# A change to a kernel

A Trainium2 kernel in raw Bass. Each change is traced through the code before it is run; then its result is given, and at the end why.

## The inputs

From the reference program:

~~~python
D_MODEL = 1024
BATCH = 1
SEQ = 512
DEPTH = 1
DEC_BATCH = 8
DEC_SEQ = 1
PAST_LEN = 256
PAGE_SIZE = 128
MIX_WIDTH = D_MODEL
SB_WIDTH = MIX_WIDTH // 2
SSM_WIDTH = MIX_WIDTH - SB_WIDTH
SB_HEAD_DIM = 64
SB_HEADS = SB_WIDTH // SB_HEAD_DIM
SB_BIAS_LO = -7.0
SB_BIAS_HI = -4.0
SSM_GROUP = 16
SSM_GROUPS = SSM_WIDTH // SSM_GROUP
SSM_STATE = 64
IN_WIDTH = 3 * SB_WIDTH + SSM_WIDTH
MEM_TOKENS = 256
MEM_HEADS = 4
MEM_HEAD_DIM = D_MODEL // MEM_HEADS
D_FF = ((8 * D_MODEL // 3 + 127) // 128) * 128
CONV_W = 3
BLOCK_Q = 128
EPS = 1e-6
DT_MIN = 1e-3
DT_MAX = 1e-1
kernel_name = "hymba_s5_stickbreaking_memxattn_convffn_step"
~~~

The reference program's inputs, by name, type and shape:

~~~text
x_prompt: float32 [1, 512, 1024]
x_sample: float32 [8, 1, 1024]
cache_sb_k: float32 [1, 20, 128, 8, 64]
cache_sb_v: float32 [1, 20, 128, 8, 64]
page_table: int32 [8, 2]
state_ssm_re: float32 [1, 8, 32, 64]
state_ssm_im: float32 [1, 8, 32, 64]
state_conv: float32 [1, 8, 2, 2816]
cache_mem_k: float32 [1, 8, 256, 4, 256]
cache_mem_v: float32 [1, 8, 256, 4, 256]
mem_prompt: float32 [1, 256, 1024]
g_mix: float32 [1, 1024]
w_in: float32 [1, 1024, 2048]
sb_bias: float32 [1, 8]
lam_re: float32 [1, 32, 64]
lam_im: float32 [1, 32, 64]
log_dt: float32 [1, 32]
b_re: float32 [1, 32, 64, 16]
b_im: float32 [1, 32, 64, 16]
c_re: float32 [1, 32, 16, 64]
c_im: float32 [1, 32, 16, 64]
d_skip: float32 [1, 512]
w_glu: float32 [1, 512, 512]
b_glu: float32 [1, 512]
g_sb_out: float32 [1, 512]
g_ssm_out: float32 [1, 512]
w_out: float32 [1, 1024, 1024]
g_mem_q: float32 [1, 1024]
g_mem_kv: float32 [1, 1024]
w_mq: float32 [1, 1024, 1024]
w_mk: float32 [1, 1024, 1024]
w_mv: float32 [1, 1024, 1024]
w_mo: float32 [1, 1024, 1024]
g_ffn: float32 [1, 1024]
w_gate: float32 [1, 1024, 2816]
w_up: float32 [1, 1024, 2816]
conv_w: float32 [1, 3, 2816]
conv_b: float32 [1, 2816]
w_down: float32 [1, 2816, 1024]
g_final: float32 [1024]
~~~

## The kernel

This version passes the check below. Parts that the changes do not touch are left out, as marked.

~~~python
from contextlib import ExitStack, contextmanager
import numpy as np
import concourse.bass as bass
from concourse import mybir
F32 = mybir.dt.float32
F32R = mybir.dt.float32r
I32 = mybir.dt.int32
ALU = mybir.AluOpType
ACT = mybir.ActivationFunctionType
AX = mybir.AxisListType
P = 128
D = 1024
KT = D // P
TP = 512
NS = 8
T = TP + NS
HALF = T // 2
EPS = 1e-6
SBW = 512
AT = SBW // P
# ... lines 21 to 28 left out
MH = 4
LANE = 32
# ... lines 31 to 33 left out
N_U, N_Q, N_K, N_V, N_MK, N_MV, N_OUT, N_MQ, N_MO, N_GU, N_DOWN, N_END = (
# ... lines 35 to 38 left out
_widths = dict(g_mix=8, g_mem_q=8, g_mem_kv=8, g_ffn=8, g_final=8, g_sb=4, g_ssm=4, b_glu=4,
# ... lines 40 to 55 left out
class Order:
    def __init__(self, eng, sem):
        self.eng, self.sem, self.count = eng, sem, 0
# ... lines 59 to 63 left out
    def loop(self, turns, per_turn):
        start = self.count
        with self.eng.Fori(0, turns) as i:
# ... lines 67 to 69 left out
def build(nc, xT, memT, wblk, cols_d, bc_d, dskip_d, consts_d, pages_d, kpool, vpool, kmem, vmem,
# ... lines 71 to 74 left out
    def sem(name):
        return ctx.enter_context(nc.semaphore(name))
    def sbuf(where, name, shape, dt=F32):
        return where.enter_context(nc.sbuf_tensor(name, shape, dt))
    with ctx:
# ... lines 80 to 82 left out
        x = sbuf(ctx, "x", [P, KT, T])
        h_hi = sbuf(ctx, "h_hi", [P, KT, T], F32R)
        h_lo = sbuf(ctx, "h_lo", [P, KT, T], F32R)
        consts = sbuf(ctx, "consts", [P, 4, P])
        ident, ntri, nones, ones = (consts[:, i, :] for i in range(4))
        cols = sbuf(ctx, "cols", [P, NCOL])
        rinv = sbuf(ctx, "rinv", [P, T])
# ... lines 90 to 98 left out
        qT = sbuf(sbctx, "qT", [P, AT, T])
        kT = sbuf(sbctx, "kT", [P, AT, T])
# ... lines 101 to 104 left out
        def cube(t, at_, a, b):
            return t[:, at_:at_ + a * b].rearrange("p (a b) -> p a b", a=a)
# ... lines 107 to 130 left out
        yT = cube(near, 5632, AT, T)
        mv = cube(far, 0, 2, D)
        mkT = cube(keys, 0, KT, MT)
        memx = mv.rearrange("p a (b t) -> p (a b) t", t=MT)
        osb = qT
        m_hi = sbuf(midctx, "m_hi", [P, KT, MT], F32R)
        m_lo = sbuf(midctx, "m_lo", [P, KT, MT], F32R)
        kpg = sbuf(midctx, "kpg", [P, 4, SBW])
        vpg = sbuf(midctx, "vpg", [P, 4, SBW])
        qdz = sbuf(midctx, "qdz", [P, AT, NS * LANE])
# ... lines 141 to 144 left out
        qm = cube(near, 0, KT, T)
        prob = near[:, 4160:6208].rearrange("p (h q t) -> p h q t", h=2, q=4)
        probT = cube(near, 6208, 2, TP)
        drow = near[:, 7232:7488]
        stat = near[:, 7488:7512].rearrange("p (h s q) -> p h s q", h=2, s=3)
        dstat = near[:, 7512:7516]
        kmd = sbuf(xctx, "kmd", [P, 3, KT * MT])
        vmd = sbuf(xctx, "vmd", [P, 2, 2 * D])
# ... lines 153 to 164 left out
        pj = ctx.enter_context(nc.psum_tensor("pj", [P, 4, 512], F32))
        aux = ctx.enter_context(nc.psum_tensor("aux", [P, 4, 512], F32))
# ... lines 167 to 172 left out
        raw_loaded = [sem(f"raw_loaded{i}") for i in range(4)]
        kpg_loaded = [sem(f"kpg_loaded{i}") for i in range(8)]
        vpg_loaded = [sem(f"vpg_loaded{i}") for i in range(8)]
        kmd_loaded = [sem(f"kmd_loaded{i}") for i in range(3)]
        vmd_loaded = [sem(f"vmd_loaded{i}") for i in range(2)]
        kv_stored = sem("kv_stored")
        stored = sem("stored")
        hi_done = sem("hi_done")
        lo_done = sem("lo_done")
        block_done = sem("block_done")
# ... lines 183 to 188 stand in the diff
        e_angle = sem("e_angle")
        e_done = sem("e_done")
        u_turned = sem("u_turned")
        rc_done = sem("rc_done")
        rc_copied = sem("rc_copied")
        y_read = sem("y_read")
        dskip_loaded = sem("dskip_loaded")
        acc_added = sem("acc_added")
        stats_done = sem("stats_done")
        root_done = sem("root_done")
# ... lines 199 to 264 left out
        o_lo = sem("o_lo")
# ... lines 266 to 275 left out
        do_turned = sem("do_turned")
        do_hi = sem("do_hi")
        do_lo = sem("do_lo")
# ... lines 279 to 289 left out
        def halves(ap):
            return ap.rearrange("p (a t) -> p a t", a=2)
        def slot(e):
            return pj[:, 2 * (e % 2):2 * (e % 2) + 2, 0:HALF]
# ... lines 294 to 296 left out
        def bank_of(h):
            return aux if h % 2 == 0 else pj
# ... lines 299 to 315 left out
        o_bank = aux[:, 3, :]
        def y_bank(a):
            return (aux, pj)[a % 2][:, 3, :]
        block = ctx.enter_context(nc.Block())
        @block.sync
        def _(sp_eng):
# ... lines 322 to 326 left out
            def load_blocks(first, last):
                with eng.Fori(0, (last - first) // 4) as i:
# ... lines 329 to 351 left out
            eng.wait_ge(evacuated, 16)
# ... lines 353 to 391 left out
            eng.wait_ge(evacuated, N_OUT + 2)
            eng.dma_start(mk_out, mkT).then_inc(stored, 16)
            eng.dma_start(mv_out, mv).then_inc(stored, 16)
            eng.wait_ge(block_done, N_OUT)
            eng.wait_ge(h_split, 16)
# ... lines 397 to 414 left out
            for kt in range(KT):
# ... lines 416 to 420 left out
        def _(pool):
# ... lines 422 to 430 left out
            nc.gpsimd.affine_select(out=never[:, :], in_=never[:, :], compare_op=ALU.is_gt, fill=-1e30, base=0,
# ... lines 432 to 456 left out
            pool.wait_ge(evacuated, 8)
# ... lines 458 to 462 left out
            with pool.Fori(0, (N_END - 18) // 4) as i:
# ... lines 464 to 466 left out
        def _(pe):
            def three(parts, first, last):
                for out, s_hi, s_lo, m_hi_, m_lo_ in parts:
                    pe.matmul(out, s_hi, m_hi_, start=first, stop=False)
                    pe.matmul(out, s_hi, m_lo_, start=False, stop=False)
                    ins = pe.matmul(out, s_lo, m_hi_, start=False, stop=last)
                return ins
            def wide_three(out, stationary, moving, first, last):
                pe.matmul(out, stationary[0], moving[0], start=first, stop=False, skip_group_check=True)
                pe.matmul(out, stationary[0], moving[1], start=False, stop=False, skip_group_check=True)
                return pe.matmul(out, stationary[1], moving[0], start=False, stop=last, skip_group_check=True)
            def weight(n, kt, width=P):
                return (w_hi[:, n % 2, kt * width:(kt + 1) * width], w_lo[:, n % 2, kt * width:(kt + 1) * width])
            def ready(n, e, i=0):
# ... lines 481 to 494 stand in the diff
                for b, w in enumerate(widths):
                    ins = pe.matmul(aux[:, bank + b, 0:w], ones, acc[:, at_:at_ + w], start=True, stop=True)
                    at_ += w
                return ins
            ready(0, 0)
            for kt in range(KT):
                pe.wait_ge(h_split, kt + 1)
                hi, lo = weight(0, kt)
                ins = three([(slot(0)[:, a, :], hi, lo, halves(h_hi[:, kt, :])[:, a, :],
                              halves(h_lo[:, kt, :])[:, a, :]) for a in range(2)], kt == 0, kt == KT - 1)
                if kt == KT - 1:
                    ins.then_inc(block_done, 1)
# ... lines 507 to 509 left out
                for a in range(2):
                    ins = pe.matmul(aux[:, a, 0:HALF], ones, halves((sq, acc)[kt % 2][:, :])[:, a, :],
                                    start=(kt == 0), stop=(kt == KT - 1))
                ins.then_inc(x_summed, 1)
            for n in range(1, 6):
                project(n, n)
            def turn_channels():
                pe.wait_ge(evacuated, 4)
                pe.wait_ge(root_done, 1)
                for a in range(AT):
                    for q in range(4):
                        moving = uT[:, a, 0:TP].rearrange("p (c j) -> p j c", j=CH)
                        for j in range(CH):
                            ins = pe.matmul(aux[GP * j:GP * (j + 1), a, P * q:P * (q + 1)],
                                            ident[:, GP * q:GP * (q + 1)], moving[:, j, :],
                                            start=(q == 0), stop=(q == 3), skip_group_check=True)
                    ins.then_inc(u_turned, 1)
            def turn_weights(g):
# ... lines 528 to 530 left out
                for r in range(4):
                    ins = pe.transpose(aux[:, g % 4, P * r:P * (r + 1)],
                                       wt[:, 4 * b + r].rearrange("p j g -> p (j g)"), ident)
                ins.then_inc(wt_turned, 1)
            turn_channels()
            project(6, 6)
            pe.wait_ge(u2_act, 1)
            pe.wait_ge(root_done, 1)
            for i in range(4):
                pe.matmul(aux[:, 3, i:i + 1], rinv[:, P * i:P * (i + 1)], ident[:, 0:1], start=True, stop=True)
            pe.matmul(aux[0:NS, 3, 4:5], rinv[:, TP:T], ident[:, 0:1], start=True, stop=True).then_inc(rc_done, 1)
# ... lines 542 to 546 left out
            project(7, 7)
# ... lines 548 to 550 left out
            for k in range(PAIRS):
                out = aux[:, 3, GP * k:GP * (k + 1)]
# ... lines 553 to 555 left out
            def chunk_states(b):
# ... lines 557 to 560 left out
                for part, w2 in enumerate((w2re, w2im)):
                    for r in range(4):
                        k = 4 * b + r
                        ins = pe.matmul(aux[:, 2 * (b % 2) + part, P * r:P * (r + 1)], w2[:, k, :], u2[:, k, :],
                                        start=True, stop=True)
                ins.then_inc(v_done, 1)
            for n in range(N_K, N_V):
                project(n, n)
                chunk_states(n - N_K)
            for n in range(N_V, N_MK):
                pair, part = divmod(n - N_V, 2)
                ready(n, N_V + pair)
                if n == N_V:
                    pe.wait_ge(v_read, 3)
                for tt in range(4):
                    bank = 2 * (pair % 2) + tt // 2
                    for j in range(4):
                        kt = 4 * part + j
                        hi, lo = weight(n, j, 2 * P)
                        h = (h_hi[:, kt, P * tt:P * (tt + 1)], h_lo[:, kt, P * tt:P * (tt + 1)])
                        wide_three(pj[:, bank, 2 * P * (tt % 2):2 * P * (tt % 2 + 1)], h, (hi, lo),
                                   kt == 0 and tt % 2 == 0, kt == KT - 1)
                for j in range(4):
                    kt = 4 * part + j
                    ins = wide_three(aux[0:NS, 1, 2 * P * pair:2 * P * (pair + 1)],
                                     (h_hi[:, kt, TP:T], h_lo[:, kt, TP:T]), weight(n, j, 2 * P),
                                     kt == 0 and pair == 0, kt == KT - 1)
                ins.then_inc(block_done, 1)
                if n == N_V:
                    for p_, w2 in enumerate((w2re, w2im)):
                        for k in range(PAIRS):
                            ins = pe.matmul(aux[:, 0, P * p_ + NS * k:P * p_ + NS * (k + 1)], w2[:, k, :],
                                            u_last[:, k, :], start=True, stop=True)
                    ins.then_inc(vs_done, 1)
            def group(q):
                return slice(GP * q, GP * (q + 1))
            def ssm_out_prompt(a):
# ... lines 598 to 604 left out
                for i in range(CH):
                    for q in range(4):
                        k = 4 * a + q
                        pe.matmul(bank[group(q), P * i:P * (i + 1)], mt[:, k, group(i)], u2[:, k, :],
                                  start=(i == 0), stop=False, skip_group_check=True)
                    for term in range(2):
                        for q in range(4):
                            k = 4 * a + q
                            stationary, moving = ((qre[:, k, i, :], ere), (qim[:, k, i, :], eim))[term]
                            ins = pe.matmul(bank[group(q), P * i + 1:P * (i + 1)], stationary,
# ... lines 615 to 617 left out
            def ssm_out_samples():
                pe.wait_ge(y_read, AT)
                for a in range(AT):
                    for term in range(3):
                        for q in range(4):
# ... lines 623 to 625 left out
                            ins = pe.matmul(pj[group(q), 3, NS * a:NS * (a + 1)], stationary, moving,
# ... lines 627 to 629 left out
            def scores(h):
                pair, r0 = h // 2, DH * (h % 2)
                if h == 0:
                    pe.wait_ge(evacuated, 12)
# ... lines 634 to 636 left out
                if h == 1:
                    pe.wait_ge(evacuated, 16)
# ... lines 639 to 644 left out
                for i in range(4):
                    ins = pe.matmul(at(h, i, P * i)[:, 0:P], ident, never[:, :], start=False, stop=(i == 3),
# ... lines 647 to 666 left out
            def decode_scores(n):
                b, t = n // PAGES, n % PAGES
                pe.wait_ge(kpg_loaded[n % 8], 16 * (n // 8 + 1))
                for pair in range(AT):
                    at_ = LANE * b + 14 - 2 * b
                    ins = pe.matmul(pj[LANE * pair:LANE * (pair + 1), 3, P * t:P * (t + 1)],
                                    qdz[:, pair, at_:at_ + LANE], key_slot(n)[:, P * pair:P * (pair + 1)],
                                    start=(n == 0), stop=(n == NS * PAGES - 1), skip_group_check=True)
                ins.then_inc(dscore_pg, 1)
            def decode_values(g):
# ... lines 677 to 680 left out
                for s in range(4):
                    flat = az[:, t].rearrange("p b w -> p (b w)")
                    at_ = LANE * (4 * c + s) + 8 - 8 * c
                    ins = pe.matmul(aux[LANE * s:LANE * (s + 1), 1, :], flat[:, at_:at_ + LANE],
# ... lines 685 to 687 left out
            def turn_decode():
                pe.wait_ge(dq_copied, 1)
                pe.wait_ge(a_exp, HEADS - 1)
                for t in range(PAGES):
                    ins = pe.transpose(aux[:, 1, P * t:P * (t + 1)], dq[:, P * t:P * (t + 1)], ident)
                ins.then_inc(dq_turned, 1)
            def cumulate_decode():
                pe.wait_ge(dsp_ready, 1)
                W = NS * HEADS
                for t, ones_ in ((0, ntri), (1, nones)):
                    pe.matmul(aux[:, 0, 2 * P:2 * P + W], ones_, dz[:, 1, W * t:W * (t + 1)], start=(t == 0),
                              stop=(t == 1))
                pe.matmul(aux[:, 0, 2 * P + W:2 * P + 2 * W], ntri, dz[:, 1, W:2 * W], start=True, stop=True).then_inc(
                    dcum_done, 1)
            def memory_sums():
                pe.wait_ge(acc_added, 4)
                pe.wait_ge(y_read, AT + 1)
                pe.matmul(pj[:, 3, 0:MT], ones, acc[:, 0:MT], start=True, stop=False)
                pe.matmul(pj[:, 3, 0:MT], ones, acc[:, MT:2 * MT], start=False, stop=True).then_inc(stats_done, 1)
# ... lines 707 to 731 left out
            def memory_keys(m):
                n, e = MK_AT[m], MK_SLOT[m]
                ready(n, e)
                for kt in range(KT):
                    if m == 0:
                        pe.wait_ge(m_split, kt + 1)
                    hi, lo = weight(n, kt)
                    ins = three([(slot(e)[:, 0, 0:MT], hi, lo, m_hi[:, kt, :], m_lo[:, kt, :])],
                                kt == 0, kt == KT - 1)
                ins.then_inc(block_done, 1)
            def gate_columns(g):
                n = GLU_AT[g]
                pe.wait_ge(lo_done, n + 1)
                for j in range(2):
                    e = GLU_SLOT[2 * g + j]
                    pe.wait_ge(evacuated, e - 1)
                    for kt in range(AT):
                        if g + j == 0:
                            pe.wait_ge(y_split, kt + 1)
                        hi, lo = (w[:, j * P:(j + 1) * P] for w in weight(n, kt, 2 * P))
                        ins = three([(slot(e)[:, a, :], hi, lo, halves(h_hi[:, AT + kt, :])[:, a, :],
                                      halves(h_lo[:, AT + kt, :])[:, a, :]) for a in range(2)],
                                    kt == 0, kt == AT - 1)
                ins.then_inc(block_done, 1)
# ... lines 756 to 777 left out
            for pair in range(AT):
                ins = pe.matmul(aux[:, 1, NS * pair:NS * (pair + 1)], dmask[:, P * pair:P * (pair + 1)],
                                sel[:, :, 0:2].rearrange("p s c -> p c s"), start=True, stop=True)
            ins.then_inc(dx_done, 1)
            for pair in range(4):
                pe.wait_ge(evacuated, N_MV + (1, 2, 4, 6)[pair])
                for part in range(2):
                    n = N_MV + 2 * pair + part
                    pe.wait_ge(lo_done, n + 1)
                    for tt in range(2):
                        for j in range(4):
                            kt = 4 * part + j
                            m = (m_hi[:, kt, P * tt:P * (tt + 1)], m_lo[:, kt, P * tt:P * (tt + 1)])
                            ins = wide_three(pj[:, 2 * (pair % 2), 2 * P * tt:2 * P * (tt + 1)], m,
                                             weight(n, j, 2 * P), kt == 0 and tt == 0, kt == KT - 1)
                    ins.then_inc(block_done, 1)
                if pair == 0:
# ... lines 795 to 810 stand in the diff
                    pe.wait_ge(root_done, 5)
                if h >= 2:
                    pe.wait_ge(p_exp, 4 * (h - 1))
                for qt in range(4):
                    for dd in range(2):
                        ins = pe.matmul(aux[:, 2 * (h % 2) + qt // 2, MT * (qt % 2):MT * (qt % 2 + 1)],
                                        qm[:, 2 * h + dd, P * qt:P * (qt + 1)], mkT[:, 2 * h + dd, :],
                                        start=(dd == 0), stop=(dd == 1))
                ins.then_inc(s_done, 1)
            def lane(h):
                return slice(LANE * h, LANE * (h + 1))
            def window(f, b):
                at_ = LANE * b + NS - 1 - b
                return qz[f // 4][:, f % 4, at_:at_ + LANE]
            def decode_keys(b):
                pe.wait_ge(kmd_loaded[b % 3], 16 * (b // 3 + 1))
                for dd in range(2):
                    for h in range(MH):
                        f = 2 * h + dd
                        ins = pe.matmul(pj[lane(h), 3, 0:MT], window(f, b), kmd[:, b % 3, MT * f:MT * (f + 1)],
                                        start=(b == 0 and dd == 0), stop=(b == NS - 1 and dd == 1),
                                        skip_group_check=True)
                ins.then_inc(kmd_used, 1)
            def memory_decode_values(b):
                pe.wait_ge(vmd_loaded[b % 2], 16 * (b // 2 + 1))
                for t in range(2):
                    flat = pz[:, t].rearrange("p c w -> p (c w)")
                    for h in range(MH):
                        at_ = LANE * (MH * b + h) + NS - 1 - b
                        ins = pe.matmul(pj[lane(h), 1, 0:MT], flat[:, at_:at_ + LANE],
                                        vmd[:, b % 2, D * t + MT * h:D * t + MT * (h + 1)],
# ... lines 842 to 849 left out
            for h in range(MH):
                pe.wait_ge(p_ready, h + 1)
                for kt in range(2):
                    if h + kt > 0:
                        pe.wait_ge(pt_copied, 2 * h + kt)
                    for qt in range(4):
                        ins = pe.transpose(pj[:, 0, P * qt:P * (qt + 1)],
                                           prob[:, h % 2, qt, P * kt:P * (kt + 1)], ident)
                    ins.then_inc(pt_done, 1)
                    if h + kt == 0:
                        pe.wait_ge(drow_ready, 1)
                        for t in range(2):
                            ins = pe.transpose(pj[:, 2, P * t:P * (t + 1)], drow[:, P * t:P * (t + 1)], ident)
# ... lines 863 to 865 left out
                if h + 2 < MH:
                    mem_scores(h + 2)
                pe.wait_ge(pt_copied, 2 * h + 2)
                if h >= 1:
                    pe.wait_ge(o_lo, h)
                for dd in range(2):
                    for kt in range(2):
                        c = MT * h + P * dd
                        ins = pe.matmul(pj[:, 2 + dd, :], mv[:, kt, c:c + P], probT[:, kt, :],
                                        start=(kt == 0), stop=(kt == 1))
                ins.then_inc(o_done, 1)
            pe.wait_ge(do_rows, 1)
# ... lines 878 to 893 stand in the diff
                    pe.wait_ge(evacuated, e - 1 + i * 4)
                    for c, width in enumerate(DOWN_CHUNKS):
                        n = N_DOWN + 3 * m + c
                        pe.wait_ge(lo_done, n + 1 + i * 12)
                        for j in range(width):
                            kt = sum(DOWN_CHUNKS[:c]) + j
                            if m == 0:
                                pe.wait_ge(a_split, kt + 1)
                            hi, lo = weight(n, j)
                            ins = three([(slot(e)[:, a, :], hi, lo, halves(a_hi[:, kt, :])[:, a, :],
                                          halves(a_lo[:, kt, :])[:, a, :]) for a in range(2)],
                                        kt == 0, kt == FT - 1)
                        ins.then_inc(block_done, 1)
# ... lines 907 to 909 left out
        def _(act):
            order = Order(act, act_order)
            def high(n, i=0, step=4):
                act.wait_ge(raw_loaded[n % 4], raw_count(n, i, step))
                if n >= 2:
                    act.wait_ge(block_done, n - 1 + i * step)
                nc.scalar.activation(w_hi[:, n % 2, :], w_raw[:, n % 4, :], ACT.Copy).then_inc(hi_done, 1)
            def square(src, width, j, i=0, per=0):
                if not (isinstance(j, int) and j == 0):
                    act.wait_ge(acc_added, j + i * per)
                nc.scalar.activation(sq[:, 0:width], src, ACT.Square).then_inc(sq_ready, 1)
# ... lines 921 to 923 left out
            def root(group, out, src, features):
                act.wait_ge(stats_done, group)
                inverse_root(out, src, features)
            def split_high(kt, gain):
                nc.scalar.activation(h_hi[:, kt, :], x[:, kt, :], ACT.Copy, scale=col(gain, kt)).then_inc(
                    h_hi_done, 1)
            eps_col = EPS
            sums01 = aux[:, 0:2, 0:HALF]
            sums23 = aux[:, 2:4, 0:HALF]
# ... lines 933 to 937 left out
            for kt in range(KT):
                act.wait_ge(x_loaded[kt // 2], 16)
                split_high(kt, "g_mix")
# ... lines 941 to 943 left out
                if kt < 2:
                    high(kt)
            high(2)
            act.wait_ge(x_summed, KT)
            nc.scalar.preload_act_table_set("natural_log_exp_and_others")
            inverse_root(halves(rinv[:, :]), sums01, D)
            for n in range(3, 8):
                high(n)
            act.wait_ge(u_zeroed, 1)
            for a in range(AT):
                act.wait_ge(u_turned, a + 1)
                ins = nc.scalar.activation(u2[:, 4 * a:4 * a + 4, :].rearrange("p k c -> p (k c)"), aux[:, a, :],
# ... lines 956 to 968 left out
            nc.scalar.activation(rinv_col[:, 0:4], aux[:, 3, 0:4], ACT.Copy)
            nc.scalar.activation(rinv_col[0:NS, 4:5], aux[0:NS, 3, 4:5], ACT.Copy).then_inc(rc_copied, 1)
            high(8)
            def copy_weights(g):
                act.wait_ge(wt_turned, g + 1)
                w2 = (w2re, w2im)[g % 2]
                nc.scalar.activation(w2[:, 4 * (g // 2):4 * (g // 2) + 4, :].rearrange("p k s -> p (k s)"),
                                     aux[:, g % 4, :], ACT.Copy).then_inc(w2_copied, 1)
            for g in range(4):
                copy_weights(g)
            high(9)
            for g in range(4, 8):
                copy_weights(g)
            high(10)
            act.wait_ge(k0_added, 1)
            for lag in range(CH):
                r = GP * (CH - 1 - lag)
                src = dskip if lag == 0 else aux[r:r + GP, 3, :].rearrange("p (k g) -> p k g", k=PAIRS)
# ... lines 987 to 989 left out
            for n in range(11, 18):
                high(n)
# ... lines 992 to 994 left out
            for pair in range(2):
                act.wait_ge(block_done, N_V + 2 * pair + 2)
                for tt in range(4):
                    ins = nc.scalar.activation(
                        vtok[:, tt, 2 * P * pair:2 * P * (pair + 1)],
                        pj[:, 2 * pair + tt // 2, 2 * P * (tt % 2):2 * P * (tt % 2 + 1)], ACT.Copy,
                        scale=rinv_col[:, tt:tt + 1])
                ins.then_inc(evacuated, 2)
            nc.scalar.activation(vs, aux[0:NS, 1, :], ACT.Copy, scale=rinv_col[0:NS, 4:5]).then_inc(vtail_read, 1)
# ... lines 1004 to 1016 left out
            def square_memory(j):
                square(memx[:, 2 * j:2 * j + 2, :].rearrange("p a t -> p (a t)"), 2 * MT, j)
# ... lines 1019 to 1029 left out
            for h in range(HEADS):
# ... lines 1031 to 1036 left out
                if h == 3:
                    root(1, rinv_m, pj[:, 3, 0:MT], D)
                if h == 6:
                    act.wait_ge(dscore_pg, NS * PAGES)
                    nc.scalar.activation(dq[:, :], pj[:, 3, 0:PAGES * P], ACT.Copy).then_inc(dq_copied, 1)
# ... lines 1042 to 1048 left out
                if h == 2:
                    act.wait_ge(y_done, AT + 1)
                    nc.scalar.activation(yT[:, :, TP:T], pj[:, 3, 0:AT * NS].rearrange("p (a b) -> p a b", a=AT),
# ... lines 1052 to 1055 left out
            for a in range(AT):
                nc.scalar.activation(yT[:, a, :], yT[:, a, :], ACT.Gelu_apprx_tanh).then_inc(gelu_done, 1)
                act.wait_ge(gelu_done, a + 1)
                nc.scalar.activation(h_hi[:, AT + a, :], yT[:, a, :], ACT.Copy).then_inc(y_hi_done, 1)
                if a == 1:
                    high(18)
            high(19)
            def gates(first, last):
                for m in range(first, last):
                    act.wait_ge(block_done, GLU_AT[m // 2] + 1)
                    nc.scalar.activation(slot(GLU_SLOT[m]), slot(GLU_SLOT[m]), ACT.Sigmoid,
                                         bias=col("b_glu", m)).then_inc(sig_done, 1)
            high(20)
            gates(0, 2)
            high(21)
            high(22)
# ... lines 1072 to 1077 left out
            high(23)
            act.wait_ge(evacuated, GLU_SLOT[3] + 1)
            square(yT[:, 0, :], T, 4)
            square(yT[:, 1, :], T, 5)
            high(24)
            square(yT[:, 2, :], T, 6)
            square(yT[:, 3, :], T, 7)
            root(2, halves(rinv[:, :]), sums23, SBW)
            high(25)
            high(26)
            high(27)
            act.wait_ge(dav_read, 1)
            for a in range(AT):
                square(osb[:, a, :], T, 8 + a)
            for s in range(8):
                kt = (AT + s) % KT
                act.wait_ge(mix_scaled, s + 1)
                src = yT if kt >= AT else osb
                nc.scalar.activation(h_hi[:, kt, :], src[:, kt % AT, :], ACT.Copy).then_inc(h_hi_done, 1)
                high(N_MV + 2 + s)
# ... lines 1098 to 1117 stand in the diff
            def mem_exp(h):
                act.wait_ge(smax_done, h + 1)
                if h >= 2:
                    act.wait_ge(pt_done, 2 * (h - 1))
                for qt in range(4):
                    nc.scalar.activation(prob[:, h % 2, qt, :],
                                         aux[:, 2 * (h % 2) + qt // 2, MT * (qt % 2):MT * (qt % 2 + 1)], ACT.Exp,
                                         bias=stat[:, h % 2, 0, qt:qt + 1],
                                         accum_out=stat[:, h % 2, 1, qt:qt + 1]).then_inc(p_exp, 1)
            mem_exp(0)
            mem_exp(1)
            act.wait_ge(drow_max, 1)
            nc.scalar.activation(drow[:, :], pj[:, 3, 0:MT], ACT.Exp, bias=dstat[:, 0:1],
                                 accum_out=dstat[:, 1:2]).then_inc(drow_exp, 1)
            for h in range(MH):
                for kt in range(2):
                    act.wait_ge(pt_done, 2 * h + kt + 1)
                    nc.scalar.activation(probT[:, kt, :], pj[:, 0, :], ACT.Copy).then_inc(pt_copied, 1)
                    if h + kt == 0:
                        act.wait_ge(dp_turned, 1)
                        act.wait_ge(z_cleared, 1)
                        nc.scalar.activation(pz.rearrange("p t (b h) w -> p t h b w", h=MH)[:, :, :, :, NS - 1],
                                             pj[:, 2, 0:2 * P].rearrange("p (t h r) -> p t h r", t=2, h=MH)
                                             [:, :, :, 0:NS], ACT.Copy).then_inc(dp_copied, 1)
                if h + 2 < MH:
                    mem_exp(h + 2)
                if h == MH - 1:
                    act.wait_ge(vmd_used, NS)
                    nc.scalar.activation(drow[:, :], pj[:, 1, 0:MT], ACT.Copy).then_inc(do_rows, 1)
                act.wait_ge(o_done, h + 1)
                nc.scalar.activation(h_hi[:, 2 * h:2 * h + 2, 0:TP], pj[:, 2:4, :], ACT.Copy).then_inc(o_hi, 1)
            act.wait_ge(do_turned, 1)
# ... lines 1150 to 1157 stand in the diff
                    high(n + 2, i)
                    act.wait_ge(evacuated, n + 3 + i * 4)
                    nc.scalar.activation(gate_keep[:, i * 2 + c, :], gate[:, c, TP:T + 2], ACT.Copy)
                    act.wait_ge(a_split, c + i * 2)
                    nc.scalar.activation(conv[:, c, :], gate[:, c, 2:T + 2], ACT.Identity,
                                         scale=cols[:, bass.ds(i * 2 + (COL["conv_w2"] + c), 1)],
                                         bias=cols[:, bass.ds(i * 2 + (COL["conv_b"] + c), 1)]
                                         ).then_inc(tap2_done, 1)
                    act.wait_ge(conv_done, c + 1 + i * 2)
                    nc.scalar.activation(conv[:, c, :], conv[:, c, :], ACT.Gelu_apprx_tanh).then_inc(ff_gelu, 1)
                    high(n + 3, i)
                    act.wait_ge(evacuated, n + 4 + i * 4)
                    nc.scalar.activation(a_hi[:, i * 2 + c, :], conv[:, c, :], ACT.Copy).then_inc(a_hi_done, 1)
            nc.scalar.preload_act_table_set("natural_log_exp_and_others")
            for m in range(KT):
                for c in range(3):
                    n = N_DOWN + 3 * m + c + 2
                    if n < N_END:
                        high(n)
                act.wait_ge(evacuated, N_DOWN + 3 + m)
                square(x[:, m, :], T, 28 + m)
            root(6, halves(rinv[:, :]), sums01, D)
        @block.vector
        def _(dve):
            order = Order(dve, dve_order)
            tt, ts, stt = nc.vector.tensor_tensor, nc.vector.tensor_scalar, nc.vector.scalar_tensor_tensor
            def add_square(j, first, width=T, group=0, i=0, per=0):
                dve.wait_ge(sq_ready, j + 1 + i * per)
                if first:
                    if group:
                        dve.wait_ge(stats_done, group - 1)
# ... lines 1189 to 1192 left out
            def split_low(kt, gain, at_):
                dve.wait_ge(h_hi_done, at_)
                stt(out=h_lo[:, kt, :], in0=x[:, kt, :], scalar=col(gain, kt), in1=h_hi[:, kt, :].bitcast(F32),
                    op0=ALU.mult, op1=ALU.subtract).then_inc(h_split, 1)
            def inverted(group):
                dve.wait_ge(root_done, group + 1)
# ... lines 1199 to 1267 left out
            for kt in range(KT):
                split_low(kt, "g_mix", kt + 1)
# ... lines 1270 to 1292 left out
            for a in range(AT):
                dve.wait_ge(block_done, a + 1)
                tt(halves(uT[:, a, :]), slot(a), halves(rinv[:, :]), ALU.mult).then_inc(evacuated, 1)
# ... lines 1296 to 1298 left out
            def project_read(n):
                dve.wait_ge(block_done, n + 1)
                if n < N_K:
                    stt(out=halves(qT[:, n - N_Q, :]), in0=slot(n), scalar=DH ** -0.5, in1=halves(rinv[:, :]),
                        op0=ALU.mult, op1=ALU.mult).then_inc(evacuated, 1)
                else:
                    tt(halves(kT[:, n - N_K, :]), slot(n), halves(rinv[:, :]), ALU.mult).then_inc(evacuated, 1)
# ... lines 1306 to 1319 left out
            tt(dskip, aux[3 * GP:P, 3, :].rearrange("p (k g) -> p k g", k=PAIRS), dskip, ALU.add).then_inc(k0_added, 1)
# ... lines 1321 to 1324 left out
            def rotate(b):
# ... lines 1326 to 1328 left out
                vr, nvi = aux[:, 2 * (b % 2), :], aux[:, 2 * (b % 2) + 1, :]
# ... lines 1330 to 1370 left out
            for part, out in enumerate((out_re, out_im)):
                ins = tt(out, out, aux[:, 0, P * part:P * (part + 1)].rearrange("p (k b) -> p k b", b=NS),
# ... lines 1373 to 1396 left out
            def read_keys(m):
                dve.wait_ge(block_done, MK_AT[m] + 1)
                nc.vector.tensor_copy(mkT[:, m, :], slot(MK_SLOT[m])[:, 0, 0:MT]).then_inc(evacuated, 1)
            def split_y(first, last):
                for a in range(first, last):
                    dve.wait_ge(y_hi_done, a + 1)
                    tt(h_lo[:, AT + a, :], yT[:, a, :], h_hi[:, AT + a, :].bitcast(F32), ALU.subtract).then_inc(
                        y_split, 1)
            def gate_y(first, last):
                for m in range(first, last):
                    dve.wait_ge(sig_done, m + 1)
                    tt(halves(yT[:, m, :]), slot(GLU_SLOT[m]), halves(yT[:, m, :]), ALU.mult).then_inc(evacuated, 1)
            def scale_y(first, last):
                for s in range(first, last):
                    stt(out=yT[:, s, :], in0=yT[:, s, :], scalar=col("g_ssm", s), in1=rinv[:, :],
# ... lines 1412 to 1415 left out
            for h in range(HEADS):
# ... lines 1417 to 1426 left out
                if h == 4:
                    nc.vector.tensor_reduce(hmask[:, :], ident.rearrange("p (m h) -> p h m", h=HEADS), AX.X, ALU.add)
                    nc.vector.tensor_reduce(sel[:, :, :].rearrange("p s c -> p (s c)"),
                                            ident.rearrange("p (m h) -> p m h", h=HEADS),
# ... lines 1431 to 1439 left out
            bias = col("sb_bias", 0, HEADS).rearrange("p (a e) -> p a e", e=2).unsqueeze(1).broadcast_to(
                [P, NS, AT, 2])
            for t in range(PAGES):
                ins = tt(dz[:, 0, :].rearrange("p (t b a e) -> p t b a e", t=PAGES, b=NS, e=2)[:, t],
                         aux[:, 1, P * t:P * (t + 1)].rearrange("p (a r e) -> p r a e", a=AT, e=2)[:, 0:NS],
# ... lines 1445 to 1454 left out
            tt(dz[:, 2, :], dz[:, 0, :], aux[:, 0, 2 * P:3 * P], ALU.add).then_inc(da_arg, 1)
# ... lines 1456 to 1473 left out
            tt(az[:, :, :, :].rearrange("p t b w -> p (t b w)").rearrange("p (h d) -> p h d", h=HEADS),
               aux[:, 1, :].rearrange("p (h d) -> p h d", h=HEADS),
# ... lines 1476 to 1478 left out
            nc.vector.tensor_copy(osb[:, :, TP:T], aux[:, 1, 0:AT * NS].rearrange("p (a b) -> p a b", b=NS)
                                  ).then_inc(dav_read, 1)
            for a in range(AT):
                add_square(8 + a, a == 0, T, 3)
            for s in range(8):
                kt = (AT + s) % KT
                if s == 2:
                    inverted(3)
                    for a in range(AT):
                        stt(out=osb[:, a, :], in0=osb[:, a, :], scalar=col("g_sb", a), in1=rinv[:, :],
                            op0=ALU.mult, op1=ALU.mult).then_inc(mix_scaled, 1)
                if s % 2 == 1:
                    pair = s // 2
                    dve.wait_ge(block_done, N_MV + s + 1)
                    nc.vector.tensor_copy(mv[:, :, 2 * P * pair:2 * P * (pair + 1)],
                                          pj[:, 2 * (pair % 2), :].rearrange("p (t c) -> p t c", t=2)
                                          ).then_inc(evacuated, 2)
# ... lines 1496 to 1519 stand in the diff
                    stt(out=halves(qm[:, i * 4 + s, :]), in0=slot(s), scalar=(D // MH) ** -0.5,
                        in1=halves(rinv[:, :]), op0=ALU.mult, op1=ALU.mult).then_inc(evacuated, 1)
            dve.wait_ge(evacuated, N_MO + 2)
            for part in range(2):
                ins = nc.vector.tensor_copy(
                    qz[part].rearrange("p f (b w) -> p f b w", w=LANE)[:, :, :, NS - 1],
                    qm[:, 4 * part:4 * part + 4, TP:T])
            ins.then_inc(qz_ready, 1)
            def mem_max(h):
# ... lines 1529 to 1531 left out
                banks = aux[:, 2 * (h % 2):2 * (h % 2) + 2, :].rearrange("p b (q k) -> p (b q) k", q=2)
# ... lines 1533 to 1544 left out
            nc.vector.tensor_reduce(dstat[:, 0:1], pj[:, 3, 0:MT], AX.X, ALU.max, negate=True).then_inc(
                drow_max, 1)
            dve.wait_ge(drow_exp, 1)
            order.done(nc.vector.reciprocal(dstat[:, 2:3], dstat[:, 1:2]))
            ts(drow[:, :], drow[:, :], dstat[:, 2:3], None, ALU.mult).then_inc(drow_ready, 1)
            for h in range(MH):
                if h + 2 < MH:
                    mem_max(h + 2)
                dve.wait_ge(o_hi, h + 1)
                tt(h_lo[:, 2 * h:2 * h + 2, 0:TP], pj[:, 2:4, :], h_hi[:, 2 * h:2 * h + 2, 0:TP].bitcast(F32),
                   ALU.subtract).then_inc(o_lo, 1)
                if h + 2 < MH:
                    mem_norm(h + 2)
            dve.wait_ge(do_hi, 1)
            tt(h_lo[:, :, TP:T].rearrange("p (h d) b -> p h d b", d=2),
# ... lines 1560 to 1567 stand in the diff
                for c in range(2):
                    def tap(name):
                        return cols[:, bass.ds(i * 2 + (COL[name] + c), 1)]
                    def prev(r):
                        return cols[:, bass.ds(i * (4 * NS) + (COL["conv_prev"] + 2 * NS * c + NS * r), NS)]
                    dve.wait_ge(block_done, N_GU + 2 * c + 1 + i * 4)
                    tt(halves(gate[:, c, 2:T + 2]), slot(0), halves(rinv[:, :]), ALU.mult).then_inc(evacuated, 1)
                    dve.wait_ge(tap2_done, c + 1 + i * 2)
                    stt(out=conv[:, c, TP:T], in0=prev(1), scalar=tap("conv_w1"), in1=conv[:, c, TP:T],
                        op0=ALU.mult, op1=ALU.add)
# ... lines 1578 to 1584 left out
                    order.done(tt(conv[:, c, :], conv[:, c, :], rinv[:, :], ALU.mult))
                    dve.wait_ge(block_done, N_GU + 2 * c + 2 + i * 4)
                    tt(halves(conv[:, c, :]), slot(1), halves(conv[:, c, :]), ALU.mult).then_inc(evacuated, 1)
# ... lines 1588 to 1590 left out
            for m in range(KT):
                e = N_DOWN + 2 + m
                dve.wait_ge(block_done, N_DOWN + 3 * m + 3)
                tt(halves(x[:, m, :]), slot(e), halves(x[:, m, :]), ALU.add).then_inc(evacuated, 1)
                add_square(28 + m, m == 0, T, 6)
            inverted(6)
            for kt in range(KT):
                stt(out=x[:, kt, :], in0=x[:, kt, :], scalar=col("g_final", kt), in1=rinv[:, :],
                    op0=ALU.mult, op1=ALU.mult).then_inc(y_scaled, 1)
def kernel(**inputs):
# ... lines 1601 to 1610 left out
    def half_blocks(w):
        return [column_block(w[D // 2 * part:D // 2 * (part + 1)], c, 2 * P)
                for c in range(w.shape[1] // (2 * P)) for part in range(2)]
    blocks = [column_block(w_in[:, o:o + SBW], c) for o in (3 * SBW, 0, SBW) for c in range(AT)]
    blocks += half_blocks(w_in[:, 2 * SBW:3 * SBW])
    blocks += [column_block(a["w_glu"][0], c, 2 * P) for c in range(2)]
    for name in ("w_mk", "w_mv", "w_out", "w_mq", "w_mo"):
        blocks += half_blocks(a[name][0]) if name == "w_mv" else [column_block(a[name][0], c) for c in range(KT)]
# ... lines 1619 to 1621 left out
    for c in range(KT):
# ... lines 1623 to 1629 left out
    parts = dict(
        g_mix=vector(a["g_mix"][0]), g_mem_q=vector(a["g_mem_q"][0]), g_mem_kv=vector(a["g_mem_kv"][0]),
        g_ffn=vector(a["g_ffn"][0]), g_final=vector(a["g_final"]), g_sb=vector(a["g_sb_out"][0]),
# ... lines 1633 to 1643 left out
    for i, m in enumerate((a["b_re"][0], a["b_im"][0], a["c_re"][0].transpose(0, 2, 1),
# ... lines 1645 to 1653 left out
    data = [
# ... lines 1655 to 1658 left out
        kc.reshape(-1, P, AT, P).transpose(0, 3, 2, 1).reshape(-1, P, SBW),
        vc.reshape(-1, P, SBW),
        km.reshape(NS, MT, KT, P).transpose(0, 3, 2, 1).reshape(NS, P, KT * MT),
        vm.reshape(NS, 2, P, D).transpose(0, 2, 1, 3).reshape(NS, P, 2 * D),
        a["state_conv"][0][:, 1],
    ]
    shapes = [(P, KT, T), (P, AT, T), (P, 4, SBW), (NS, SBW), (P, 2, PAIRS, NS + 1), (P, FT, 2 + NS), (NS, FF),
              (P, KT, MT), (P, 2, D)]
    nc = bacc.Bacc("TRN2", target_bir_lowering=False, num_devices=1)
    arrays, args = {}, []
    for i, m in enumerate(data):
        arrays[f"in_{i}"] = np.ascontiguousarray(m)
        args.append(nc.dram_tensor(f"in_{i}", m.shape, mybir.dt.from_np(m.dtype), kind="ExternalInput").ap())
    for i, shape in enumerate(shapes):
# ... lines 1673 to 1680 left out
    return (y[None, :TP], y[TP:, None],
# ... lines 1682 to 1685 left out
            rows(mk).reshape(1, 1, MT, MH, D // MH), mv.transpose(1, 0, 2).reshape(1, 1, MT, MH, D // MH),
# ... lines 1687 to 1689 left out
~~~

## The check

Each version is built for the chip and then run in the instruction-level simulator with its race detector on. The run must end, and the outputs must be finite and agree with the reference within bounds. A version can fail by a data race, a semaphore race, a deadlock, NaN or inf, wrong values, a read of memory that it has not written, or a refusal by the build. The simulator fills memory that was never written with NaN and refuses most reads of bytes that still belong to an earlier tile.

## Change 1, to the kernel above

~~~diff
--- before.py
+++ after.py
@@ -183,6 +183,7 @@
         evacuated = sem("evacuated")
         h_hi_done = sem("h_hi_done")
         h_split = sem("h_split")
+        tile_passed = sem("tile_passed")
         sq_ready = sem("sq_ready")
         x_squared = sem("x_squared")
         x_summed = sem("x_summed")
@@ -481,14 +482,28 @@
                 pe.wait_ge(lo_done, n + 1 + i * 4)
                 if e >= 2:
                     pe.wait_ge(evacuated, e - 1 + i * 4)
-            def project(n, e, i=0, split_from=None):
-                ready(n, e, i)
-                for kt in range(KT):
+            def project(n, e, split_from=None, order=range(KT), passing=False):
+                ready(n, e)
+                for at_, kt in enumerate(order):
                     if split_from is not None:
-                        pe.wait_ge(h_split, split_from + kt + 1)
+                        pe.wait_ge(h_split, split_from + at_ + 1)
                     hi, lo = weight(n, kt)
                     ins = three([(slot(e)[:, a, :], hi, lo, halves(h_hi[:, kt, :])[:, a, :],
-                                  halves(h_lo[:, kt, :])[:, a, :]) for a in range(2)], kt == 0, kt == KT - 1)
+                                  halves(h_lo[:, kt, :])[:, a, :]) for a in range(2)], at_ == 0, at_ == KT - 1)
+                    if passing and at_ < KT - 1:
+                        ins.then_inc(tile_passed, 1)
+                ins.then_inc(block_done, 1)
+            def project_by_half(n, e):
+                ready(n, e)
+                for a in range(2):
+                    if a == 1:
+                        pe.wait_ge(do_lo, 1)
+                    for kt in range(KT):
+                        if a == 0 and kt % 2 == 0:
+                            pe.wait_ge(o_lo, kt // 2 + 1)
+                        hi, lo = weight(n, kt)
+                        ins = three([(slot(e)[:, a, :], hi, lo, halves(h_hi[:, kt, :])[:, a, :],
+                                      halves(h_lo[:, kt, :])[:, a, :])], kt == 0, kt == KT - 1)
                 ins.then_inc(block_done, 1)
             def feature_sums(bank, widths):
                 at_ = 0
@@ -795,16 +810,17 @@
                     pe.wait_ge(acc_added, 12)
                     pe.wait_ge(dav_read, 1)
                     feature_sums(0, (HALF, HALF)).then_inc(stats_done, 1)
-            pe.wait_ge(h_split, 16)
-            with pe.Fori(0, 2) as i:
-                for s in range(4):
-                    project(N_OUT + s, N_OUT + 2 + s, i)
+            for s in range(8):
+                if s == 0:
+                    project(N_OUT, N_OUT + 2, split_from=8, order=[(AT + a) % KT for a in range(KT)])
+                else:
+                    project(N_OUT + s, N_OUT + 2 + s, passing=s == 7)
+            project(N_MQ, N_MQ + 2, split_from=16)
             pe.wait_ge(acc_added, 20)
             pe.wait_ge(root_done, 4)
             feature_sums(0, (HALF, HALF)).then_inc(stats_done, 1)
-            with pe.Fori(0, 2) as i:
-                for s in range(4):
-                    project(N_MQ + s, N_MQ + 2 + s, i, split_from=16 if s == 0 else None)
+            for s in range(1, 8):
+                project(N_MQ + s, N_MQ + 2 + s)
             def mem_scores(h):
                 if h == 0:
                     pe.wait_ge(evacuated, N_MO + 2)
@@ -878,16 +894,16 @@
             for dd in range(2):
                 ins = pe.transpose(pj[:, 0, P * dd:P * (dd + 1)], drow[:, P * dd:P * (dd + 1)], ident)
             ins.then_inc(do_turned, 1)
-            pe.wait_ge(o_lo, MH)
-            pe.wait_ge(do_lo, 1)
-            with pe.Fori(0, 2) as i:
-                for s in range(4):
-                    project(N_MO + s, N_MO + 2 + s, i)
+            for s in range(8):
+                if s == 0:
+                    project_by_half(N_MO, N_MO + 2)
+                else:
+                    project(N_MO + s, N_MO + 2 + s, passing=s == 7)
+            project(N_GU, N_GU + 2, split_from=24)
             pe.wait_ge(acc_added, 28)
             feature_sums(0, (HALF, HALF)).then_inc(stats_done, 1)
-            with pe.Fori(0, (N_DOWN - N_GU) // 4) as i:
-                for s in range(4):
-                    project(N_GU + s, N_GU + 2 + s, i, split_from=24 if s == 0 else None)
+            for n in range(N_GU + 1, N_DOWN):
+                project(n, n + 2)
             with pe.Fori(0, 2) as i:
                 for m in range(4):
                     e = N_DOWN + 2 + m
@@ -1098,20 +1114,19 @@
                 if s == 1:
                     act.wait_ge(mix_scaled, AT)
                     root(3, halves(rinv[:, :]), sums01, SBW)
-            def residual(base, j0):
-                for i in range(2):
-                    for s in range(4):
-                        high(base + 2 + s, i)
-                        act.wait_ge(evacuated, base + 3 + s + i * 4)
-                        square(x[:, i * 4 + s, :], T, j0 + s, i, 4)
-            def next_norm(group, gain, free):
-                act.wait_ge(block_done, free)
-                for kt in range(KT):
-                    split_high(kt, gain)
-                    if kt == 1:
-                        root(group, halves(rinv[:, :]), sums01, D)
-            residual(N_OUT, 12)
-            next_norm(4, "g_mem_q", N_MQ)
+            def residual(base, j0, group, gain, passed):
+                for s in range(8):
+                    high(base + 2 + s)
+                    if s == 7:
+                        for kt in range(KT - 1):
+                            act.wait_ge(tile_passed, passed + kt + 1)
+                            split_high(kt, gain)
+                    act.wait_ge(evacuated, base + 3 + s)
+                    if s == 7:
+                        split_high(7, gain)
+                    square(x[:, s, :], T, j0 + s)
+                root(group, halves(rinv[:, :]), sums01, D)
+            residual(N_OUT, 12, 4, "g_mem_q", 0)
             for i in range(2):
                 for s in range(4):
                     high(N_MQ + 2 + s, i)
@@ -1150,8 +1165,7 @@
             do_tiles = pj[:, 0, 0:2 * P].rearrange("p (d h r) -> p h d r", d=2, h=MH)[:, :, :, 0:NS]
             nc.scalar.activation(h_hi[:, :, TP:T].rearrange("p (h d) b -> p h d b", d=2), do_tiles,
                                  ACT.Copy).then_inc(do_hi, 1)
-            residual(N_MO, 20)
-            next_norm(5, "g_ffn", N_GU)
+            residual(N_MO, 20, 5, "g_ffn", KT - 1)
             for i in range(FT // 2):
                 for c in range(2):
                     n = N_GU + 2 * c
@@ -1496,24 +1510,23 @@
                 dve.wait_ge(h_hi_done, 8 + s + 1)
                 src = yT if kt >= AT else osb
                 tt(h_lo[:, kt, :], src[:, kt % AT, :], h_hi[:, kt, :].bitcast(F32), ALU.subtract).then_inc(h_split, 1)
-            def residual(base, group, j0):
+            def residual(base, group, j0, gain, at_):
                 for s in range(8):
+                    if s == 7:
+                        for kt in range(KT - 1):
+                            split_low(kt, gain, at_ + kt + 1)
                     dve.wait_ge(block_done, base + s + 1)
                     tt(halves(x[:, s, :]), slot(s), halves(x[:, s, :]), ALU.add).then_inc(evacuated, 1)
+                    if s == 7:
+                        split_low(7, gain, at_ + 8)
                     add_square(j0 + s, s == 0, T, group)
-            def next_norm(group, gain, at_):
-                split_low(0, gain, at_ + 1)
-                split_low(1, gain, at_ + 2)
                 inverted(group)
-                for kt in range(2, KT):
-                    split_low(kt, gain, at_ + kt + 1)
             dve.wait_ge(h_split, 16)
             for part in range(2):
                 nc.vector.memset(qz[part], 0.0)
             nc.vector.memset(pz, 0.0).then_inc(z_cleared, 1)
             dve.wait_ge(z_cleared, 1)
-            residual(N_OUT, 4, 12)
-            next_norm(4, "g_mem_q", 16)
+            residual(N_OUT, 4, 12, "g_mem_q", 16)
             with dve.Fori(0, 2) as i:
                 for s in range(4):
                     dve.wait_ge(block_done, N_MQ + s + 1 + i * 4)
@@ -1560,8 +1573,7 @@
                pj[:, 0, 0:2 * P].rearrange("p (d h r) -> p h d r", d=2, h=MH)[:, :, :, 0:NS],
                h_hi[:, :, TP:T].rearrange("p (h d) b -> p h d b", d=2).bitcast(F32),
                ALU.subtract).then_inc(do_lo, 1)
-            residual(N_MO, 5, 20)
-            next_norm(5, "g_ffn", 24)
+            residual(N_MO, 5, 20, "g_ffn", 24)
             nc.vector.memset(gate[:, :, 0:2], 0.0).then_inc(gate_pads, 1)
             dve.wait_ge(gate_pads, 1)
             with order.loop(FT // 2, 4) as i:
~~~

### Trace

1. The diff, hunk by hunk.
- A new semaphore, `tile_passed`.
- `project` loses `i` and gains an order and `passing`. `project_by_half` is new and writes `slot(e)[:, 0]`, then `slot(e)[:, 1]`, of `pj`.
- PE OUT/MQ: loops are unrolled, `h_split >= 16` goes, and MQ block 0 moves ahead of the sums in `aux` banks 0 and 1.
- PE MO/GU: `o_lo >= MH` and `do_lo >= 1` no longer precede MO. They sit inside `project_by_half`. GU block 0 moves ahead of its sums and GU is unrolled.
- ACT: `residual` now splits `x` into `h_hi` inside s=7, then runs root. `next_norm` goes, at OUT and at MO.
- DVE: `residual` splits into `h_lo` inside s=7, and `next_norm` goes, at OUT and at MO.

2. Constants. The block list has u, q, k at 4 each, v at 4, GLU at 2, then MK, MV, OUT, MQ, MO at 8 each. Hence N_MV=26, N_OUT=34, N_MQ=42, N_MO=50, N_GU=58. With D_FF=2816, FT=22 and N_DOWN=58+44=102. The DVE reads `slot(s)` where PE writes `slot(N_OUT + 2 + s)`, which agrees only for an even N_OUT.

3. First OUT block. Does the order match the splits? The DVE splits kt=(AT+s)%KT, that is 4,5,6,7,0,1,2,3, raising `h_split` from 8 to 16. PE walks the same order and waits 9 to 16. `start` is at at_=0 (kt=4) and `stop` at at_=7 (kt=3). Each tile is split before its read, so the removed `h_split >= 16` is covered.

4. ACT at s=7 of OUT. `high(43)` first waits `block_done >= 42`, the end of block 41, the last OUT block. Can this lock? Block 41 needs `lo_done >= 42` (high(41), issued at s=5) and `evacuated >= 42`, which the DVE reaches after s=5 (34+3+5). Neither needs the DVE's s=7 turn. PE finishes, ACT runs seven splits with `tile_passed` already 7, and the DVE follows on `h_hi_done` 17 to 23, evacuates block 41 (evacuated=44), ACT's wait for 44 opens, split 7 makes `h_hi_done` 24, and `split_low(7)` follows. There is no cycle.

5. Overwriting h while PE reads. For kt=0..6 the increment sits on the last of six matmuls of the tile. The Trainium skill's TensorE page says matmuls start and end in program order, so the reads of both halves are over. For kt=7, ACT waits `evacuated >= 44`, which follows `block_done`. The DVE's `h_lo[kt]` write waits on `h_hi_done`, which ACT raised after those waits. For reads of new x, ACT waited `evacuated >= 43` at s=6, covering x[0..6], and x[7] has the 44 wait. The DVE's own read of x is ordered through the same chain. This closes.

6. MQ block 0 ahead of the sums. `ready(42, 44)` needs `lo_done >= 43` (high(42), at s=6) and `evacuated >= 43`; both hold. It then waits `h_split` 17 to 24, which needs no statistics. Squares reach `acc_added` 20, PE sums, ACT's root(4) waits `stats_done` 4, and the DVE's `inverted(4)` waits for it before MQ evacuation. MQ block 1 waits `evacuated >= 44`, already met. No cycle here. `rinv` is not read by the residual adds, so root(4) disturbs none of them.

7. Second residual. `tile_passed` gains 7 more, from 7 to 14, and ACT waits 8 to 14 with passed=KT-1=7. Only PE increments it. `h_split` runs 25 to 32 with `split_from=24`, and `h_hi_done` from 24 matches. Unrolled GU has n=59..101 with e=n+2, the same counts as the former `i * 4` form. The counts agree.

8. `project_by_half(50, 52)`. Its slot is 52%2=0, so `slot(52)` is `pj[:, 0:2, 0:260]`. Half a=0 is bank 0, columns 0 to 259. The decode columns of h (512 to 519) lie in half 1, so for the SBUF operands a wait for `do_lo` before a=1 is enough. For kt=0,2,4,6 the waits are `o_lo` 1,2,3,4, which cover `h_lo[2h:2h+2, 0:512]`, and `h_hi` behind it.

9. Who else has bank 0 of `pj` then? Just before, PE runs `pe.transpose(pj[:, 0, P * dd:P * (dd + 1)], drow..., ident)` for dd=0,1, filling columns 0 to 255, and increments `do_turned`. ACT waits `do_turned` and reads `do_tiles = pj[:, 0, 0:2 * P]` into `h_hi`, raising `do_hi`. The DVE waits `do_hi` and reads the same `pj[:, 0, 0:2 * P]`, raising `do_lo`. Does PE wait for either before a=0 writes bank 0?

10. The waits between the transposes and the first matmul: `lo_done >= 51`, `evacuated >= 51`, `o_lo >= 1`. High(50) was issued at s=6 of the MQ phase. The MQ evacuations brought `evacuated` to 52 before the memory scores. `o_lo >= 1` was met in the h=1 turn. None follows from `do_hi` or `do_lo`. Even `o_lo >= 4` at kt=6 precedes the DVE's wait for `do_hi`. The only `do_lo` wait stands at a=1, after all 24 matmuls of a=0.

11. Consequence. At kt=0 PE issues a `start=True` matmul into `pj[:, 0, 0:260]`, over the transposed decode rows, with nothing to hold it behind the ACT and DVE reads. The former `do_lo >= 1` ahead of the MO loop was the line that freed bank 0. The skill's PSUM page says that a TensorE write and a ScalarE or VectorE read on one bank and quadrant at once collide. The overwrite could also give wrong decode rows, but the unordered access comes first.

12. Remaining use of bank 0. The earlier probability transposes are freed by `pt_copied >= 8`, waited before the last value matmuls, and banks 2 and 3 are not touched by slot 52. Block 51 goes to banks 2 and 3, after `do_lo`, which follows the last `o_lo`.

13. Forecast. The OUT, MQ and GU movements and `tile_passed` are ordered. The MO half-projection writes `pj` bank 0 while ACT and the DVE still have to read the decode transposes from it, with no wait on any schedule. The race detector should report this before any output is compared.

Verdict before the run: it fails with a data race (chance of passing: 3 in 100).

### Result

The version failed with a data race.

~~~text
PsumBankConflict: PSUM bank conflict (core 0): Activation READ(pj) and the earlier PE WRITE(pj) both use PSUM bank 0, partitions 0-31, and nothing orders them: the earlier instruction is PE instruction #3010 and engine Activation is only synchronized with PE instructions through #3002.
Prior Instruction I-4224 :  PE Matmult out=[dt.float32@pj_set:[[2048, 128], [1, 260]]] in=[dt.float32r@h_lo_set+1040:[[4160, 128], [1, 260]], dt.float32r@w_hi_set+256:[[2048, 128], [1, 128]]] start_tensor_calc=False stop_tensor_calc=False tile_size=(128, 128) tile_position=(0, 0) 
Current Instruction I-7981 : ACT Activation wait:S[do_turned]>=1 out=[dt.float32r@h_hi_set+512:[[4160, 128], [520, 8], [1, 8]]] in=[dt.float32@pj_set:[[2048, 128], [32, 4], [128, 2], [1, 8]], 0, 1, 0] func=ActivationFunctionType.Copy  update:S[do_hi]++1
~~~

## Trying a fix

Steps 9 to 11 found this. I-4224 writes `pj` bank 0 (`h_lo_set+1040`: kt=2, a=0); I-7981 reads `do_tiles` there. The decode transposes need a bank that `do_lo` protects: bank 1, whose rows ACT copied before `do_rows`. Its later a=1 writer already waits.

~~~diff
--- before.py
+++ after.py
@@ -893,5 +893,5 @@
             pe.wait_ge(do_rows, 1)
             for dd in range(2):
-                ins = pe.transpose(pj[:, 0, P * dd:P * (dd + 1)], drow[:, P * dd:P * (dd + 1)], ident)
+                ins = pe.transpose(pj[:, 1, P * dd:P * (dd + 1)], drow[:, P * dd:P * (dd + 1)], ident)
             ins.then_inc(do_turned, 1)
             for s in range(8):
@@ -1163,5 +1163,5 @@
                 nc.scalar.activation(h_hi[:, 2 * h:2 * h + 2, 0:TP], pj[:, 2:4, :], ACT.Copy).then_inc(o_hi, 1)
             act.wait_ge(do_turned, 1)
-            do_tiles = pj[:, 0, 0:2 * P].rearrange("p (d h r) -> p h d r", d=2, h=MH)[:, :, :, 0:NS]
+            do_tiles = pj[:, 1, 0:2 * P].rearrange("p (d h r) -> p h d r", d=2, h=MH)[:, :, :, 0:NS]
             nc.scalar.activation(h_hi[:, :, TP:T].rearrange("p (h d) b -> p h d b", d=2), do_tiles,
                                  ACT.Copy).then_inc(do_hi, 1)
@@ -1571,5 +1571,5 @@
             dve.wait_ge(do_hi, 1)
             tt(h_lo[:, :, TP:T].rearrange("p (h d) b -> p h d b", d=2),
-               pj[:, 0, 0:2 * P].rearrange("p (d h r) -> p h d r", d=2, h=MH)[:, :, :, 0:NS],
+               pj[:, 1, 0:2 * P].rearrange("p (d h r) -> p h d r", d=2, h=MH)[:, :, :, 0:NS],
                h_hi[:, :, TP:T].rearrange("p (h d) b -> p h d b", d=2).bitcast(F32),
                ALU.subtract).then_inc(do_lo, 1)
~~~

Half a=0 then meets only the probability tiles in bank 0, which `pt_copied >= 8` has freed. The transposes enter bank 1 after `do_rows`, and half a=1 enters it after `do_lo`, so both decode reads are over. No count and no space total changes. What remains is a fault hidden behind the first, or an unprinted user of bank 1; both look unlikely. Chance of passing: 85 in 100.

The patched version passed the check.

The pass confirms that the printed and unprinted users of `pj` bank 1 leave room for the decode transposes; it was not run on a chip. The patch cures the fault and keeps the early half a=0, adding no wait. With the transposes left in bank 0, a wait for `do_lo` before a=0 would also mend it, at the price of that overlap.

## Why change 1 failed

The rule comes from the message and from the Trainium skill's PSUM page: two engines on one bank and quadrant must be ordered. Before the change, `pe.wait_ge(do_lo, 1)` ahead of the MO loop protected bank 0 for both readers, ACT and the DVE. By that page a chip can raise the collision error and corrupt reads; the overwrite can also destroy decode rows (not run).

The trace in hindsight. The forecast was right. Steps 9 to 11 decided it: both readers of `pj` bank 0 were listed, then every PE wait before a=0 was shown not to depend on them. One slip: step 10 says "High(50) was issued at s=6 of the MQ phase". That ACT loop runs s from 0 to 3 inside i, and 44 + 2 + 4 = 50 falls at i=1, s=2; the conclusion stands. The patched version keeps the `tile_passed` splits and the early MQ and GU blocks, so its pass supports the closures of steps 3 to 7 in the simulator.

To carry over. When a wait is moved later inside a block to start matmuls early, check what it protected on the output side too: a wait for SBUF operands may also be the only one that frees the PSUM bank being written.
